# A change to a kernel

A Trainium2 kernel in raw Bass. Each change is traced through the code before it is run; then its result is given, and at the end why.

## The inputs

From the reference program:

~~~python
D_MODEL = 1024
BATCH = 1
SEQ = 1024
DEPTH = 1
DEC_BATCH = 8
DEC_SEQ = 4
PAST_LEN = 1024
PAGE_SIZE = 128
D_MIX = D_MODEL
MLA_HEADS = 8
QK_NOPE_DIM = 64
QK_ROPE_DIM = 32
QK_HEAD_DIM = QK_NOPE_DIM + QK_ROPE_DIM
V_HEAD_DIM = 64
Q_LORA_RANK = 256
KV_LORA_RANK = 128
MLA_WIDTH = MLA_HEADS * V_HEAD_DIM
RET_HEADS = 8
RET_DK = 64
RET_DV = 64
RET_WIDTH = RET_HEADS * RET_DV
RET_CHUNK = 128
ROPE_THETA = 10000.0
QUERY_BLOCK = 128
IN_SIZES = (Q_LORA_RANK, KV_LORA_RANK, QK_ROPE_DIM, RET_HEADS * RET_DK, RET_HEADS * RET_DK, RET_HEADS * RET_DV, RET_WIDTH)
D_IN = sum(IN_SIZES)
PEER_KEYS = 128
PEER_EXPERTS = PEER_KEYS * PEER_KEYS
PEER_HEADS = 8
PEER_QDIM = 256
PEER_TOPK = 16
PEER_BLOCK = 256
EPS = 1e-6
kernel_name = "hymba_mla_retnet_peer_step"
_drawn_inputs = setup_inputs
def setup_inputs(seed: int = 0) -> dict:
    key = jax.random.key(seed)
    ks = jax.random.split(key, 24)
    n_pages = PAST_LEN // PAGE_SIZE
    n_used = DEC_BATCH * n_pages
    n_pool = n_used + n_used // 4
    def nrm(k, shape, scale):
        return jax.random.normal(k, shape, jnp.float32) * scale
    def gain(k, shape):
        return 1.0 + 0.02 * jax.random.normal(k, shape, jnp.float32)
    page_table = jax.random.permutation(ks[0], n_pool)[:n_used].reshape(DEC_BATCH, n_pages).astype(jnp.int32)
    return {
        'x_prompt': nrm(ks[1], (BATCH, SEQ, D_MODEL), 1.0),
        'x_sample': nrm(ks[2], (DEC_BATCH, DEC_SEQ, D_MODEL), 1.0),
        'cache_kv_latent': nrm(ks[3], (DEPTH, n_pool, PAGE_SIZE, KV_LORA_RANK), 1.0),
        'cache_k_rope': nrm(ks[4], (DEPTH, n_pool, PAGE_SIZE, QK_ROPE_DIM), 1.0),
        'state_ret': nrm(ks[5], (DEPTH, DEC_BATCH, RET_HEADS, RET_DK, RET_DV), 0.5),
        'page_table': page_table,
        'attn_norm_w': gain(ks[6], (DEPTH, D_MODEL)),
        'w_in': nrm(ks[7], (DEPTH, D_MODEL, D_IN), D_MODEL ** -0.5),
        'q_a_norm_w': gain(ks[8], (DEPTH, Q_LORA_RANK)),
        'w_uq': nrm(ks[9], (DEPTH, Q_LORA_RANK, MLA_HEADS * QK_HEAD_DIM), Q_LORA_RANK ** -0.5),
        'q_norm_w': gain(ks[10], (DEPTH, QK_HEAD_DIM)),
        'kv_a_norm_w': gain(ks[11], (DEPTH, KV_LORA_RANK)),
        'w_ukv': nrm(ks[12], (DEPTH, KV_LORA_RANK, MLA_HEADS * (QK_NOPE_DIM + V_HEAD_DIM)), KV_LORA_RANK ** -0.5),
        'k_norm_w': gain(ks[13], (DEPTH, QK_HEAD_DIM)),
        'ret_norm_w': gain(ks[14], (DEPTH, RET_WIDTH)),
        'w_o': nrm(ks[15], (DEPTH, D_MIX, D_MODEL), D_MIX ** -0.5),
        'ffn_norm_w': gain(ks[16], (DEPTH, D_MODEL)),
        'w_peer_q': nrm(ks[17], (DEPTH, D_MODEL, PEER_HEADS * PEER_QDIM), D_MODEL ** -0.5),
        'peer_sub_keys1': nrm(ks[18], (DEPTH, PEER_KEYS, PEER_QDIM // 2), (PEER_QDIM // 2) ** -0.5),
        'peer_sub_keys2': nrm(ks[19], (DEPTH, PEER_KEYS, PEER_QDIM // 2), (PEER_QDIM // 2) ** -0.5),
        'peer_u': nrm(ks[20], (DEPTH, PEER_EXPERTS, D_MODEL), D_MODEL ** -0.5),
        'peer_v': nrm(ks[21], (DEPTH, PEER_EXPERTS, D_MODEL), 0.3),
    }
def setup_inputs(seed=0):
    import zlib
    import numpy as np
    out = dict(_drawn_inputs(seed))
    spreads = {}
    factors = {'q_a_norm_w': 8.0,
     'q_norm_w': 7.205,
     'k_norm_w': 8.0,
     'ret_norm_w': 3.692,
     'ffn_norm_w': 2.708}
    for name, (base, spread) in spreads.items():
        noise = np.random.default_rng([zlib.crc32(name.encode()), seed]).standard_normal(out[name].shape)
        drawn = base * np.exp(spread * noise) if base else spread * noise
        out[name] = __import__('jax').numpy.asarray(drawn.astype(out[name].dtype))
    for name, factor in factors.items():
        out[name] = (out[name] * factor).astype(out[name].dtype)
    return out
~~~

## The kernel

This version passes the check below. Parts that the changes do not touch are left out, as marked.

~~~python
from contextlib import ExitStack
import concourse.bass as bass
from concourse import mybir
ALU = mybir.AluOpType
ACT = mybir.ActivationFunctionType
F32 = mybir.dt.float32
I32 = mybir.dt.int32
U32 = mybir.dt.uint32
AX_X = mybir.AxisListType.X
P = 128
D = 1024
DC = D // P
TILES = 8
ST = 32
SEQS, STEPS = 8, 4
PAGES = 8
H = 8
NOPE, ROPE = 64, 32
QK = NOPE + ROPE
QR, KVR = 256, 128
LAT = QR + KVR + ROPE
K = 16
SLOTS = H * K
GROUPS, GS = 4, 32
U_RING, V_RING = 8, 9
PIECE = 256
N_IN, N_LAT, N_O, N_PQ = 10, 2, 4, 8
O_0 = N_IN + N_LAT
# ... lines 29 to 31 left out
B_TILES = (2, 3)
# ... lines 33 to 35 left out
SCALE = QK ** -0.5
LOWEST = -3.0e38
class Steps:
    def __init__(self, eng, sem):
        self.eng, self.sem, self.n, self.last = eng, sem, 0, None
    def done(self, instruction):
        instruction.then_inc(self.sem, 1)
        self.n += 1
        self.last = (self.sem, self.n)
    def raises(self, instruction, sem, value):
        instruction.then_inc(sem, 1)
        self.last = (sem, value)
    def wait(self, behind=0):
        if self.last is None:
            return
        sem, value = self.last
        if behind:
            assert sem is self.sem
            if value > behind:
                self.eng.wait_ge(sem, value - behind)
# ... lines 56 to 85 left out
def in_order(t):
    return S_TILE + 1 if t == TILES else t + (t > S_TILE)
# ... lines 88 to 113 left out
def wide_no(t, j):
    return WIDE_NO[t, j]
def square_no(t, j):
    return SQUARE_NO[t, j]
def over(ap, axis, shape):
    return ap.unsqueeze(axis).to_broadcast(shape)
# ... lines 120 to 126 stand in the diff
                        R_sample):
    with ExitStack() as ctx:
        mix_rows = nc.dram_tensor("mix_rows", (ST, D), F32).ap()
        pair_rows = nc.dram_tensor("pair_rows", (P, D), F32).ap()
        def sb(name, shape, dt=F32):
            return ctx.enter_context(nc.sbuf_tensor(name, shape, dt))
        def sem(name):
            return ctx.enter_context(nc.semaphore(name))
        ps = ctx.enter_context(nc.psum_tensor("ps", [P, 8, 512], F32))
        acc = ps[:, 0:2, :]
        def bank(i, n=P, w=512):
            return ps[0:n, 2 + i, 0:w]
        ident = sb("ident", [P, P])
        attn_wc = sb("attn_wc", [P, DC])
        qa_wc = sb("qa_wc", [P, 2])
        q_wb = sb("q_wb", [P, QK])
        k_wb = sb("k_wb", [P, QK])
        kva_wb = sb("kva_wb", [P, KVR])
# ... lines 145 to 158 stand in the diff
        ss = sb("ss", [P, 4])
        lat = sb("lat", [P, LAT])
        latn = sb("latn", [P, QR + KVR])
        latT = sb("latT", [P, 3, P])
        kT = sb("kT", [P, H, D])
        vN = sb("vN", [P, TILES, 512])
        qT = sb("qT", [P, H, P])
        rq = qT[:, 0:4, :].rearrange("p h q -> p (h q)")
        rk = qT[:, 4:8, :].rearrange("p h q -> p (h q)")
        rv = sb("rv", [P, 512])
        th = sb("th", [P, 512])
        R = sb("R", [P, 4, 64])
        root_x = sb("root_x", [P, 16])
        root_y = sb("root_y", [P, 16])
        root_t = sb("root_t", [P, 16])
        ms8 = sb("ms8", [P, 16])
        mx = sb("mx", [P, H])
# ... lines 176 to 185 left out
        place_p = sb("place_p", [P, P])
        place_s = sb("place_s", [ST, P])
        spread = sb("spread", [ST, P])
# ... lines 189 to 197 left out
        kd = arena[:, 3328:3840]
        sqk = xT[:, :, :].rearrange("p c q -> p (c q)")[:, 0:512]
        inT = xT
        inT_s = arena[:, 0:1024].rearrange("p (h i) -> p h i", h=H)
        osq = sqk
        oret = mix[:, 512:1024]
        rqT = mix[:, 0:512].rearrange("p (r q) -> p r q", r=4)
        rkT = mix[:, 512:1024].rearrange("p (r q) -> p r q", r=4)
        scores = arena[:, 0:2048].rearrange("p (b k) -> p b k", b=2)
# ... lines 207 to 216 left out
        codesT = sb("codesT", [P, 2, SLOTS], U32)
        coefT = sb("coefT", [P, 2, GS])
        Z = sb("Z", [P, GS * GS])
        h_cur = sb("h_cur", [P, D])
# ... lines 221 to 229 stand in the diff
                return wbuf[:, b].rearrange("p c n -> p (c n)")
            ring = (u_ring, v_ring)[(b - 2) // 4]
            at = 2 * ((b - 2) % 4)
            return ring[:, at:at + 2, :].rearrange("p a d -> p (a d)")
# ... lines 234 to 255 left out
        BATCH = 4
        spare_k = kT[:, :, 512:1024]
        spare_v = vN[:, 4:8, :].rearrange("p t c -> p (t c)")
        def of_s(t, one, other):
            return one if t == TILES else other
# ... lines 261 to 305 left out
        prob = arena[:, 1152:2180]
        pT = arena[:, 2304:3456]
# ... lines 308 to 314 stand in the diff
            return spare_k[:, 2 * (b % BATCH) + j // 4, (j % 4) * KVR:(j % 4 + 1) * KVR]
        first_in = sem("first_in")
        const_in = sem("const_in")
        const_set = sem("const_set")
        tile_in = sem("tile_in")
# ... lines 320 to 322 left out
        vec = sem("vector_steps")
        act_s = sem("scalar_steps")
        squares = sem("squares")
        wide_ready = sem("wide_ready")
# ... lines 327 to 330 left out
        lat_stored = sem("lat_stored")
        latT_ps = sem("latT_ps")
        latT_ready = sem("latT_ready")
        th_ready = sem("th_ready")
        rg_ready = sem("rg_ready")
# ... lines 336 to 343 stand in the diff
        kT_ps = sem("kT_ps")
        qT_ready = sem("qT_ready")
        kT_ready = sem("kT_ready")
        rT_ps = sem("rT_ps")
# ... lines 348 to 354 stand in the diff
        scores_ps = sem("scores_ps")
        scores_ready = sem("scores_ready")
# ... lines 357 to 369 left out
        h_moved = sem("h_moved")
# ... lines 371 to 373 left out
        gelu_done = sem("gelu_done")
        coefT_done = sem("coefT_done")
# ... lines 376 to 430 left out
        sT_ready = sem("sT_ready")
# ... lines 432 to 436 left out
        s_pT_b = sem("s_pT_b")
        s_o_ps = sem("s_o_ps")
# ... lines 439 to 445 stand in the diff
        OUT = [4, 4, 4, 2, 2, 2]
# ... lines 447 to 455 left out
        PEER = [[2, 2], [2, 2], [2, 1], [2, 2], [2, 2], [1, 2], [2, 2], [1, 2], [2, 2]]
        TURN_OVER = 4
        def sites():
            bounds = []
            for t in range(TILES + 1):
                at = (t - 1) * SLOTS + sum(sum(two) for two in PEER[TURN_OVER:])
# ... lines 462 to 471 left out
        class Pace:
            def __init__(self, stretch):
                self.stretch, self.bounds, self.step, self.at = stretch, sites(), 0, 0
            def __call__(self):
                upto = self.bounds[self.step]
# ... lines 477 to 482 left out
        def group_no(t, g):
            return GROUPS * t + g
        block = ctx.enter_context(nc.Block())
        @block.sync
        def _(sp):
# ... lines 488 to 494 stand in the diff
                    sp.dma_start(mix[0:ST], mix_rows).then_inc(s_mix_in, 16)
# ... lines 496 to 502 stand in the diff
                    return
                loaded.add((t, w))
                b, _, held = PIECE_HOME[t, w]
                if held:
                    sp.wait_ge(piece_done, PIECE_AT[held] + 1)
                n = {N_IN: 2 * 768, N_IN + 1: 2 * 512}.get(w, DC * PIECE)
                sp.dma_start(piece_of(t, w)[:, 0:n], weights[w][:, 0:n]).then_inc(w_in_buf[b], 16)
            def store_latents(t, latent, pe, n):
# ... lines 511 to 519 stand in the diff
                    if t in HOSTS and w in (6, 8):
# ... lines 521 to 523 left out
                if t == 0:
                    for w in range(O_0, O_0 + 8):
                        load_piece(0, w)
                if t in GUESTS:
                    load_pair(t)
# ... lines 529 to 553 stand in the diff
                for w in range(O_0 + 2, PQ_0 + 2):
                    load_piece(t, w)
# ... lines 556 to 564 left out
            def load_guest(g):
                sp.wait_ge(dot_done, (g - 2) * SLOTS)
# ... lines 567 to 570 left out
            def load_pair(t):
                sp.wait_ge(piece_done, PIECE_AT[t - 1, PIECES - 1] + 1)
                sp.wait_ge(pair_out, 32 * (GUESTS.index(t) + 1))
# ... lines 574 to 614 left out
            def load_pages_tables(i):
                sp.wait_ge(scores_ready, H * B_TILES[i] + 5)
                sp.dma_start(rpages, rope_pages).then_inc(s_pages_in, 16)
                sp.wait_ge(lat_stored, 32 * (S_TILE + 2))
# ... lines 619 to 621 left out
            def store_states():
# ... lines 623 to 627 left out
                sp.dma_start(mix_rows[:, 512:1024], th[0:ST]).then_inc(s_mix_out, 16)
            load_tile(0)
            for dst, src in ((ident, eye), (attn_wc, attn_w)):
                sp.dma_start(dst[:], src).then_inc(first_in, 16)
            for w in range(2):
# ... lines 633 to 641 stand in the diff
            for w in range(O_0, PIECES):
                load_piece(TILES, w)
                if w == O_0 + 3:
                    store_y(TILES - 2)
            sp.dma_start(R_prompt.rearrange("(r h) k v -> (h k) r v", h=2), R[:]).then_inc(R_stored, 16)
# ... lines 647 to 649 left out
            sp.wait_ge(lat_stored, 32 * (TILES + 1))
# ... lines 651 to 655 left out
        def _(pool):
            pool.iota(iota16[:], [[1, K]], channel_multiplier=0, allow_small_or_imprecise_dtypes=True).then_inc(const_set, 1)
            pool.memset(Z[:], 0.0).then_inc(const_set, 1)
            def u_rows(t, k):
                i = t * SLOTS + k
                if i == 0:
                    pool.wait_ge(first_codes, 1)
                    pool.wait_ge(piece_done, PIECE_AT[0, O_0 + 3] + 1)
                elif i == K:
                    pool.wait_ge(handed, 1)
                elif k % GS == 0:
                    pool.wait_ge(handed, group_no(t, k // GS) + 1)
# ... lines 668 to 673 left out
            def v_rows(t, g, j):
                v = t * SLOTS + g * GS + j
                if v == 0:
                    pool.wait_ge(piece_done, PIECE_AT[0, O_0 + 7] + 1)
                if v >= V_RING:
                    pool.wait_ge(v_done, v - V_RING + 1)
                at = g * GS + (j if t == TILES else (j % 4) * 8 + j // 4)
# ... lines 681 to 697 left out
        def _(pe):
# ... lines 699 to 706 left out
            def v_round(t, g, r):
                if g == 0 and r == 0:
                    set_acc(t)
                if r == 0:
                    pe.wait_ge(Z_ready, group_no(t, g) + 1)
                last = r >= 14 and g == (0 if t == TILES else GROUPS - 1)
                for half in range(2):
                    for j in range(2 * r, 2 * r + 2):
                        c = j % 4
                        v = t * SLOTS + g * GS + j
                        at = (j if t == TILES else 8 * c + j // 4) * GS
# ... lines 718 to 723 left out
            def turn(t, j, src, n):
                if t == TILES and j == 1:
                    pe.wait_ge(s_mix_in, 16)
                else:
                    pe.wait_ge(wide_ready, wide_no(t, j))
# ... lines 729 to 750 left out
            def turn_guest(t):
                pe.wait_ge(g_x_ready, HOSTS.index(t) + 1)
# ... lines 753 to 755 left out
            def guest_piece(t, w):
                if w == 0:
                    pe.wait_ge(g_xT_b, HOSTS.index(t) + 1)
# ... lines 759 to 778 left out
            def project_all(t, n, slots):
# ... lines 780 to 785 left out
                for w in range(N_IN):
# ... lines 787 to 790 left out
                    if t in HOSTS and w == 0:
                        pe.wait_ge(g_xT_a, HOSTS.index(t) + 1)
# ... lines 793 to 813 left out
            def latents(t, n):
                pe.wait_ge(lat_ready, in_order(t) + 1)
# ... lines 816 to 825 left out
            def queries(t, n):
# ... lines 827 to 830 left out
                pe.wait_ge(latT_ready, in_order(t) + 1)
# ... lines 832 to 837 left out
                mm.then_inc(piece_done, 1)
# ... lines 839 to 845 stand in the diff
                for h in range(H):
# ... lines 847 to 853 stand in the diff
            def retention_inner(t, n):
                pe.wait_ge(rT_ready, in_order(t) + 1)
                rqT_, rkT_ = of_s(t, (rqT_s, rkT_s), (rqT, rkT))
                for h in range(H):
                    a = 64 * (h % 2)
                    mm = pe.matmul(ps[0:n, 2 + (0, 5)[h % 2], (h // 2) * P:(h // 2) * P + n],
                                   rkT_[a:a + 64, h // 2, 0:n], rqT_[a:a + 64, h // 2, 0:n], start=True, stop=True)
                mm.then_inc(inner_ps, 1)
# ... lines 862 to 869 stand in the diff
                weights_landed(t, N_IN + 1)
                pe.wait_ge(rotated, in_order(t) + 1)
                uk, uv = ukv_of(t)
                pe.matmul(bank(3), latT[:, 2, :], uk, start=True, stop=True)
                mm = pe.matmul(bank(4), latT[:, 2, :], uv, start=True, stop=True)
# ... lines 875 to 880 stand in the diff
                retention_inner(t, P)
# ... lines 882 to 899 stand in the diff
            def attention(t, s):
                if s < H:
                    if s == 0:
                        pe.wait_ge(o_taken, in_order(t) + 1)
                        pe.wait_ge(qT_ready, t + 1)
                        pe.wait_ge(kT_ready, t + 1)
                    else:
# ... lines 907 to 913 stand in the diff
                    if s >= 2:
# ... lines 915 to 1015 left out
            def batch_softmax(i, slots):
                pe.wait_ge(sT_ready, i + 1)
# ... lines 1018 to 1020 left out
                pe.transpose(ps[:, 5, 304:304 + STEPS], sT[0:STEPS, PAGES].rearrange("p b c -> p (b c)"),
                             ident[0:STEPS, 0:STEPS]).then_inc(s_ps, 1)
# ... lines 1023 to 1026 left out
                pe.transpose(ps[0:STEPS, 5, 0:P], prob[:, 1024:1028], ident[:]).then_inc(s_pT_ps, 1)
# ... lines 1028 to 1040 left out
                pe.transpose(ps[:, 5, 2 * P:3 * P], ol[:, :], ident[:]).then_inc(s_oT_ps, 1)
            def sample_batch(i, slots):
# ... lines 1043 to 1045 left out
                pe.wait_ge(wide_ready, wide_no(t, 1))
# ... lines 1047 to 1064 left out
            def sample_mixer(slots):
                t, n = TILES, ST
                pe.wait_ge(wide_ready, wide_no(S_TILE, 1))
# ... lines 1068 to 1072 left out
                pe.wait_ge(rg_ready, in_order(t) + 1)
# ... lines 1074 to 1078 left out
                pe.transpose(ps[0:64, 4, 0:32], kp2n[0:n, :], ident[0:n, 0:n]).then_inc(s_q_ps, 1)
# ... lines 1080 to 1104 left out
                for h in range(H):
# ... lines 1106 to 1109 left out
                    if h == 0:
                        pe.wait_ge(inner_ready, in_order(t) + 1)
# ... lines 1112 to 1115 left out
                pe.wait_ge(o_taken, in_order(t) + 1)
# ... lines 1117 to 1143 left out
        def _(act):
            own = Steps(act, act_s)
# ... lines 1146 to 1152 stand in the diff
                    act.wait_ge(Zs_set, 1)
                elif group_no(t, g) >= 1:
                    act.wait_ge(v_done, group_no(t, g) * GS)
# ... lines 1156 to 1164 left out
            def put_y(t):
                act.wait_ge(v_done, min((t + 1) * SLOTS, TILES * SLOTS + GS))
# ... lines 1167 to 1190 left out
            def square_sum(src, n, width, at, wide=junk):
                own.wait()
                out = wide if width == D else junk_lat
                return act.activation(out[0:n, 0:width], src, ACT.Square, accum_out=ss[0:n, at:at + 1])
            def norm_in(t, n):
# ... lines 1196 to 1202 stand in the diff
            def norm_guest(g):
                act.wait_ge(g_x_in, 16 * (GUESTS.index(g) + 1))
# ... lines 1205 to 1207 left out
            def guest_turned(t):
                act.wait_ge(g_turned, HOSTS.index(t) + 1)
# ... lines 1210 to 1215 left out
            def take_guest_pieces(t, i):
# ... lines 1217 to 1221 left out
                elif i < 4:
                    if i == 3:
                        act.wait_ge(pair_out, 32 * HOSTS.index(t) + 32)
# ... lines 1225 to 1228 left out
            def lat_squares(t, n):
# ... lines 1230 to 1233 left out
                if t:
                    act.wait_ge(lat_stored, 32 * in_order(t))
# ... lines 1236 to 1272 left out
            def qkv(t):
                own.done(q_squares(t, P))
                if t in B_TILES:
                    act.wait_ge(kv_ps, B_TILES.index(t) + 1)
# ... lines 1277 to 1289 left out
            def retention(t, n, banks):
                act.wait_ge(rT_ps, in_order(t) + 1)
                own.wait()
                rqT_, rkT_ = of_s(t, (rqT_s, rkT_s), (rqT, rkT))
                if t == TILES:
# ... lines 1295 to 1301 stand in the diff
                    w = (t + 1) * P
                    own.raises(act.activation(scores[:, s % 2, 0:w], scores[:, s % 2, 0:w], ACT.Exp, bias=nb[:, s:s + 1],
                                              scale=SCALE, accum_out=sums[:, s:s + 1]), prob_ready, H * t + s + 1)
# ... lines 1305 to 1437 left out
            def batch_softmax(i, slots):
# ... lines 1439 to 1447 left out
                act.wait_ge(y_stored, 16 * (B_TILES[i] - 1))
                own.raises(act.activation(pT[:, 0:512], ps[:, 6, :], ACT.Copy), s_pT_a, i + 1)
                slots()
            def sample_batch(i, slots):
                first, end = BATCH * i, BATCH * (i + 1)
                act.wait_ge(y_stored, 16 * (B_TILES[i] - 1))
                if B_TILES[i] in HOSTS:
                    act.wait_ge(pair_out, 32 * (HOSTS.index(B_TILES[i]) + 1))
# ... lines 1456 to 1501 left out
        def _(dve):
            own = Steps(dve, vec)
            def do(instruction_of, *args, behind=0, **kwargs):
                own.wait(behind)
                own.done(instruction_of(*args, **kwargs))
            def do_signal(sem_, value, instruction_of, *args, behind=0, **kwargs):
                own.wait(behind)
                own.raises(instruction_of(*args, **kwargs), sem_, value)
# ... lines 1510 to 1517 left out
            def make_coefs(t, g):
                at = slice(g * GS, (g + 1) * GS)
# ... lines 1520 to 1527 stand in the diff
                u = u_ring[:, i % U_RING, :]
                dve.tensor_tensor_reduce(u, u, xn[:, t % 2], 1.0, 0.0, ALU.mult, ALU.add,
                                         dots[:, k:k + 1]).then_inc(dot_done, 1)
# ... lines 1531 to 1537 left out
            def hand_numbers(t, g):
                if t >= 2 and g == 0:
                    dve.wait_ge(v_done, SLOTS * (t - 1))
                at = slice(g * GS, (g + 1) * GS)
                do_signal(handed, group_no(t, g) + 1, dve.transpose, codesT[:, t % 2, at], codes[:, t % 2, at])
            def hand_sample():
# ... lines 1544 to 1550 left out
                dve.wait_ge(v_done, SLOTS * (t - 1))
# ... lines 1552 to 1559 left out
            def norm_in(t, n):
                dve.wait_ge(squares, square_no(t, 1))
                at = of_s(t, 1, 0)
# ... lines 1563 to 1573 left out
            def rotate(dst, src, cos, sin, tmp, shape, signal=None):
                half = shape[-1] // 2
# ... lines 1576 to 1582 left out
            def heads(ap, d=64):
                return ap.rearrange("p (h d) -> p h d", d=d)
            def half(ap, a):
                return ap.rearrange("p (r a) d -> p a r d", a=2)[:, a]
            def rotate_retention(t, n, w, b, dst, signal=None):
                if t in GUESTS:
                    dve.wait_ge(pair_in, 16 * (GUESTS.index(t) + 1))
# ... lines 1590 to 1598 left out
            def latents(t, n):
# ... lines 1600 to 1603 left out
                if t:
                    dve.wait_ge(lat_stored, 32 * in_order(t))
# ... lines 1606 to 1608 left out
            def latents_turned(t, n):
                dve.wait_ge(latT_ps, in_order(t) + 1)
# ... lines 1611 to 1624 left out
            def rotated_key(dst, n):
                rows = rope_s if n == ST else rope_t
                do(dve.tensor_tensor, kpw[0:n], lat[0:n, QR + KVR:], k_wb[0:n, NOPE:], ALU.mult)
                rotate(dst.unsqueeze(1), kpw[0:n].unsqueeze(1), rows[0:n, 0:32].unsqueeze(1),
# ... lines 1629 to 1634 stand in the diff
                do(dve.tensor_reduce, ms8[:, 8:16], heads(sqk), AX_X, ALU.add)
                do(dve.tensor_scalar, ms8[:, 8:16], ms8[:, 8:16], ss[:, 3:4], None, ALU.add)
                do(dve.tensor_scalar, root_x[:, 0:16], ms8[:], 1.0 / QK, EPS, ALU.mult, ALU.add)
# ... lines 1638 to 1662 left out
            def group_root(o):
# ... lines 1664 to 1666 left out
                do(dve.tensor_tensor, heads(o), heads(o), over(root_y[0:n, 0:8], 2, [n, H, 64]), ALU.mult)
            def group_gate(o):
                do(dve.tensor_tensor, o, o, ret_wb[:], ALU.mult)
# ... lines 1670 to 1696 stand in the diff
                    dve.wait_ge(probT_ps, H * t + h + 1)
# ... lines 1698 to 1702 left out
                if s == H + 1:
                    dve.wait_ge(pv_ps, H * (t + 1))
                    do(dve.reciprocal, sums[:], sums[:])
                    do_signal(wide_ready, wide_no(t, 1), dve.tensor_tensor, heads(mix[:, 0:512]), heads(bank(4)),
# ... lines 1707 to 1713 stand in the diff
                dve.wait_ge(piece_done, PIECE_AT[t, O_0 + 3] + 1)
                do_signal(h_ready, t + 1, dve.tensor_tensor, resid[0:n, 512:], resid[0:n, 512:], bank(3, n), ALU.add)
            def norm_ffn(t, n):
# ... lines 1717 to 1727 stand in the diff
                    do(dve.max, values[:, 0:8], src, behind=i)
                for values, indices, src, copy in sets:
                    do(dve.max_index, indices[:, 0:8], values[:, 0:8], src, behind=b)
# ... lines 1731 to 1796 left out
            def project(t, n, slots):
                def head_before(h):
# ... lines 1799 to 1805 stand in the diff
                    dve.wait_ge(g_turned, HOSTS.index(t) + 1)
                    do_signal(g_xT_a, HOSTS.index(t) + 1, dve.tensor_tensor, xT_of(t + 1)[:, 0:4], heads(bank(2), P),
                              over(attn_wc[:, 0:4], 2, [P, 4, P]), ALU.mult)
# ... lines 1809 to 1812 left out
                if t == 0:
                    dve.wait_ge(const_in, 16 * N_CONST)
# ... lines 1815 to 1833 left out
            def gate(t, n):
                dve.wait_ge(th_ready, in_order(t) + 1)
# ... lines 1836 to 1841 left out
            def prompt_front(t, slots):
                project(t, P, slots)
                qkv(t, slots)
                slots()
# ... lines 1846 to 1852 stand in the diff
                slots()
# ... lines 1854 to 1894 left out
            def sample_retention(slots):
                t, n = TILES, ST
                dve.wait_ge(inner_ps, in_order(t) + 1)
# ... lines 1898 to 1928 left out
                dve.wait_ge(o_ps, in_order(t) + 1)
# ... lines 1930 to 1936 left out
            def pages_keys(b):
# ... lines 1938 to 1941 left out
                raw, k3, tmp = (heads(a, ROPE) for a in (raw_rows[b % BATCH], kp, kpt))
# ... lines 1943 to 1946 left out
            def key_sums(b, slots):
                c = b % BATCH
                for j in range(PAGES + 1):
# ... lines 1950 to 1954 left out
                    do_signal(kn_taken, m + 1, dve.tensor_reduce, ss_k[0:n, c, j * 8:(j + 1) * 8], heads(sqn[m % 2][0:n, :]), AX_X, ALU.add)
                pages = ss_k[:, c, 0:64].rearrange("p (j h) -> p j h", j=PAGES)
# ... lines 1957 to 1962 stand in the diff
                ry = root_s[1].rearrange("p (b c) -> p b c", b=BATCH)
# ... lines 1964 to 1969 left out
            def batch_softmax(i, slots):
# ... lines 1971 to 1979 left out
                dve.wait_ge(y_stored, 16 * (B_TILES[i] - 1))
# ... lines 1981 to 2054 left out
def shape_constants():
    import numpy as np
    f = np.float32
    def rope(pos, width):
        half = width // 2
        inv = (f(10000.0) ** (-np.arange(half, dtype=f) / f(half))).astype(f)
        ang = pos.astype(f)[:, None] * inv[None, :]
        c, s = np.cos(ang).astype(f), np.sin(ang).astype(f)
        return np.concatenate([c, c, -s, s], 1)
# ... lines 2064 to 2071 stand in the diff
        i = np.arange(c, dtype=f)
        diff = i[None, :] - i[:, None]
        return np.where(diff[None] >= 0, np.exp(lg[:, None, None] * np.maximum(diff, 0)[None]), 0).astype(f)
# ... lines 2075 to 2080 left out
    within = inner(STEPS)
    s_in = np.zeros((ST, H, ST), f)
    for b in range(SEQS):
# ... lines 2084 to 2091 stand in the diff
        s_same=same, eye=np.eye(P),
        place_rows=np.eye(P)[:, [32 * (i % 4) + i // 4 for i in range(P)]],
        place_new=np.array([[float(i // 32 == n % 4 and i % 32 == n // 4) for i in range(P)] for n in range(ST)]),
        spread_new=np.tile(np.eye(ST), (1, 4)),
    )
    return {k: np.ascontiguousarray(v, dtype=f) for k, v in out.items()}
def kernel(x_prompt, x_sample, cache_kv_latent, cache_k_rope, state_ret, page_table, attn_norm_w, w_in,
# ... lines 2099 to 2117 left out
    ins = dict(
# ... lines 2119 to 2125 left out
        ret_w=np.asarray(ret_norm_w)[0], ffn_w=np.asarray(ffn_norm_w)[0],
# ... lines 2127 to 2145 left out
~~~

## The check

Each version is built for the chip and then run in the instruction-level simulator with its race detector on. The run must end, and the outputs must be finite and agree with the reference within bounds. A version can fail by a data race, a semaphore race, a deadlock, NaN or inf, wrong values, a read of memory that it has not written, or a refusal by the build. The simulator fills memory that was never written with NaN and refuses most reads of bytes that still belong to an earlier tile.

## Change 1, to the kernel above

~~~diff
--- before.py
+++ after.py
@@ -120,7 +120,7 @@
 def hybrid_decoder_step(nc, x_prompt, x_sample, cache_latent, cache_rope, state, page_table,
                         attn_w, weights, qa_w, q_w, kva_w, w_ukT, k_w, ret_w,
                         ffn_w, keys1T, keys2T, up_rows, down_rows,
-                        rope_rows, rope_pages, mask_rows, mask_new, decay_in, decay_cross, decay_k,
+                        rope_rows, rope_pages, causal_rows, mask_new, upto_rows, decay_out, decay_k,
                         decay_state, s_decay_in, s_decay_cross, s_decay_k, s_decay_state, s_same,
                         eye, place_rows, place_new, spread_new,
                         y_prompt, y_sample, lat_prompt, pe_prompt, R_prompt, lat_sample, pe_sample,
@@ -145,14 +145,17 @@
         ret_wb = sb("ret_wb", [P, 512])
         k1T = sb("k1T", [P, P])
         k2T = sb("k2T", [P, P])
-        dec_cross = sb("dec_cross", [P, H])
+        dec_out = sb("dec_out", [P, H])
+        causal = sb("causal", [P, P])
+        upto = sb("upto", [P, P])
+        none = causal[:, 0:1]
         dec_k = sb("dec_k", [P, H])
         dec_state = sb("dec_state", [P, 4])
         iota16 = sb("iota16", [P, K])
         ptab = sb("ptab", [1, SEQS * PAGES], I32)
         resid = sb("resid", [P, D])
         rope_t = sb("rope_t", [P, 192])
-        table = sb("table", [P, D])
+        ffn_wb = sb("ffn_wb", [P, D])
         wbuf = sb("wbuf", [P, 2, DC, PIECE])
         xT = sb("xT", [P, DC, P])
         mix = sb("mix", [P, D])
@@ -221,9 +224,6 @@
         codes = sb("codes", [P, 2, SLOTS], U32)
         gates = sb("gates", [P, 2, SLOTS])
         dots = sb("dots", [P, SLOTS])
-        gelus = sb("gelus", [P, SLOTS])
-        coefs = sb("coefs", [P, SLOTS])
-        dec_in = table[:, :].rearrange("p (h i) -> p h i", h=H)
         def piece_of(t, w):
             b = PIECE_HOME[t, w][0]
             if b < 2:
@@ -308,7 +308,7 @@
         sqn = [pT[:, 0:512], pT[:, 512:1024]]
         ss_k = arena[:, 3456:3744].rearrange("p (b c) -> p b c", b=BATCH)
         kpw8 = arena[:, 3744:4000]
-        root_s = (table[:, 0:288], table[:, 288:576], table[:, 576:864])
+        root_s = (lat[:, 0:288], latn[:, 0:288], th[:, 0:288])
         mla_s = qflat[0:ST, 0:512]
         Zs = kT[:, 0]
         def page(b, j):
@@ -336,8 +336,6 @@
         rotated = sem("rotated")
         kd_ready = sem("kd_ready")
         raw_ready = sem("raw_ready")
-        mask_in = sem("mask_in")
-        ffn_in = sem("ffn_in")
         v_ready = sem("v_ready")
         qk_ready = sem("qk_ready")
         qT_ps = sem("qT_ps")
@@ -348,7 +346,7 @@
         rT_ready = sem("rT_ready")
         inner_ps = sem("inner_ps")
         inner_ready = sem("inner_ready")
-        cross_ps = sem("cross_ps")
+        state_ps = sem("state_ps")
         R_ready = sem("R_ready")
         o_ps = sem("o_ps")
         o_taken = sem("o_taken")
@@ -439,7 +437,7 @@
         s_o = sem("s_o")
         s_oT_ps = sem("s_oT_ps")
         s_oT = sem("s_oT")
-        N_CONST = 14
+        N_CONST = 17
         PROJECT = [3, 3, 4, 4, 3, 3]
         QKV = [3, 2, 3, 3, 2, 2]
         ATTEND = [4] * H + [5, 5]
@@ -488,7 +486,6 @@
             def load_tile(t):
                 if t:
                     sp.wait_ge(h_moved, t)
-                    sp.wait_ge(wide_ready, wide_no(t - 1, 2))
                 if t == TILES:
                     sp.dma_start(resid[0:ST], x_sample).then_inc(tile_in, 16)
                     sp.wait_ge(s_mix_out, 16 * 2)
@@ -496,7 +493,6 @@
                     return
                 sp.dma_start(resid[:], x_prompt[t * P:(t + 1) * P, :]).then_inc(tile_in, 16)
                 sp.dma_start(rope_t[:], rope_rows[t * P:(t + 1) * P, :]).then_inc(tile_in, 16)
-                sp.dma_start(table[:], decay_in).then_inc(tile_in, 16)
             loaded = set()
             def load_piece(t, w):
                 if (t, w) in loaded:
@@ -511,9 +507,6 @@
                 sp.wait_ge(lat_ready, in_order(t) + 1)
                 sp.dma_start(latent, latn[0:n, QR:QR + KVR]).then_inc(lat_stored, 16)
                 sp.dma_start(pe, lat[0:n, QR + KVR:LAT]).then_inc(lat_stored, 16)
-            def load_mask(t):
-                sp.wait_ge(inner_ready, in_order(t) + 1)
-                sp.dma_start(table[:, 0:(t + 1) * P], mask_rows[:, (TILES - 1 - t) * P:TILES * P]).then_inc(mask_in, 16)
             def front(t):
                 for w in range(N_IN if t in GUESTS else 0 if t else 2, O_0):
                     load_piece(t, w)
@@ -529,25 +522,15 @@
                 if t >= 2:
                     store_y(t - 2)
                 store_latents(t, lat_prompt[t * P:(t + 1) * P, :], pe_prompt[t * P:(t + 1) * P, :], P)
-                load_mask(t)
                 if t == S_TILE:
                     load_piece(TILES, N_IN)
                     store_latents(TILES, lat_sample, pe_sample, ST)
                 if t in B_TILES:
                     load_pages_tables(B_TILES.index(t))
                 load_piece(t, O_0)
-                if t == B_TILES[0]:
-                    load_piece(t, O_0 + 1)
-                if t in B_TILES:
-                    sp.wait_ge(sT_ready, B_TILES.index(t) + 1)
-                    sp.dma_start(table[:], ffn_w.partition_broadcast(P)).then_inc(ffn_in, 16)
-                if t != B_TILES[0]:
-                    load_piece(t, O_0 + 1)
+                load_piece(t, O_0 + 1)
                 if t == S_TILE:
                     store_states()
-                if t not in B_TILES:
-                    sp.wait_ge(scores_ready, H * (t + 1))
-                    sp.dma_start(table[:], ffn_w.partition_broadcast(P)).then_inc(ffn_in, 16)
                 if t == B_TILES[-1]:
                     sp.wait_ge(s_mla_taken, 1)
                     sp.dma_start(mix_rows[:, 0:512], mla_s).then_inc(s_mix_out, 16)
@@ -633,9 +616,10 @@
                 load_piece(0, w)
             for dst, src in ((kva_wb, kva_w.partition_broadcast(P)), (qa_wc, qa_w),
                              (q_wb, q_w.partition_broadcast(P)), (k_wb, k_w.partition_broadcast(P)),
-                             (ret_wb, ret_w.partition_broadcast(P)), (dec_cross, decay_cross), (dec_k, decay_k),
+                             (ret_wb, ret_w.partition_broadcast(P)), (dec_out, decay_out), (dec_k, decay_k),
                              (dec_state, decay_state), (k1T, keys1T), (k2T, keys2T), (ptab, page_table),
-                             (place_p, place_rows), (place_s, place_new), (spread, spread_new)):
+                             (place_p, place_rows), (place_s, place_new), (spread, spread_new),
+                             (causal, causal_rows), (upto, upto_rows), (ffn_wb, ffn_w.partition_broadcast(P))):
                 sp.dma_start(dst[:], src).then_inc(const_in, 16)
             for t in range(TILES):
                 front(t)
@@ -839,7 +823,6 @@
             def heads_turn(t):
                 pe.wait_ge(qk_ready, t + 1)
                 pe.wait_ge(inner_ready, in_order(t) + 1)
-                pe.wait_ge(R_ready, t + 2)
                 for h in range(H):
                     mm = pe.transpose(ps[0:QK, 2 + (0, 5)[h // 4], (h % 4) * P:(h % 4 + 1) * P], qbuf[:, h, :], ident[:])
                 mm.then_inc(qT_ps, 1)
@@ -847,7 +830,7 @@
                     mm = pe.transpose(ps[0:QK, 2 + (3, 4)[h // 4], (h % 4) * P:(h % 4 + 1) * P], kbuf[:, h, :], ident[:])
                 mm.then_inc(kT_ps, 1)
             def retention_turn(t, n, banks):
-                for src, b in zip((rq, rk), banks):
+                for src, b in zip((rq, of_s(t, rk, kd)), banks):
                     for r in range(4):
                         mm = pe.transpose(ps[:, 2 + b, r * P:r * P + n], src[0:n, r * P:(r + 1) * P], ident[0:n, 0:n])
                 mm.then_inc(rT_ps, 1)
@@ -862,8 +845,12 @@
             def retention_out(t, n):
                 pe.wait_ge(inner_ready, in_order(t) + 1)
                 for h in range(H):
-                    mm = pe.matmul(ps[0:n, 3, h * 64:(h + 1) * 64], (inT if n == P else inT_s)[0:n, h, 0:n], rv[0:n, h * 64:(h + 1) * 64],
-                                   start=True, stop=True)
+                    a, at = 64 * (h % 2), 256 * (h % 2) + (h // 2) * 64
+                    out = ps[0:n, 3, h * 64:(h + 1) * 64] if t == TILES else ps[:, 3 + h % 2, at:at + 64]
+                    mm = pe.matmul(out, (inT if n == P else inT_s)[0:n, h, 0:n], rv[0:n, h * 64:(h + 1) * 64],
+                                   start=True, stop=(t == TILES))
+                    if t < TILES:
+                        mm = pe.matmul(out, rqT[a:a + 64, h // 2, :], R[a:a + 64, h // 2, :], start=False, stop=True)
                 mm.then_inc(o_ps, 1)
             def qkv_and_retention(t, slots):
                 queries(t, P)
@@ -875,6 +862,7 @@
                 mm.then_inc(kv_ps if t in B_TILES else piece_done, 1)
                 slots()
                 pe.wait_ge(rg_ready, in_order(t) + 1)
+                pe.wait_ge(kd_ready, t + 1)
                 retention_turn(t, P, (5, 0))
                 slots()
                 slots()
@@ -882,18 +870,13 @@
                 slots()
                 pe.wait_ge(raw_ready, t + 1)
                 pe.wait_ge(v_ready, t + 1)
-                pe.wait_ge(R_ready, t + 1)
-                pe.wait_ge(kd_ready, t + 1)
                 for h in range(H):
                     a = 64 * (h % 2)
-                    pe.matmul(ps[:, 4 + h % 2, (h // 2) * 64:(h // 2 + 1) * 64], rqT[a:a + 64, h // 2, :], R[a:a + 64, h // 2, :],
-                              start=True, stop=True)
-                for h in range(H):
-                    a = 64 * (h % 2)
-                    mm = pe.matmul(ps[a:a + 64, 6, (h // 2) * 64:(h // 2 + 1) * 64], kd[:, h * 64:(h + 1) * 64],
+                    mm = pe.matmul(ps[a:a + 64, 4, (h // 2) * 64:(h // 2 + 1) * 64], kd[:, h * 64:(h + 1) * 64],
                                    rv[:, h * 64:(h + 1) * 64], start=True, stop=True)
-                mm.then_inc(cross_ps, 1)
-                slots()
+                mm.then_inc(state_ps, 1)
+                slots()
+                pe.wait_ge(R_ready, 2 * t + 1)
                 retention_out(t, P)
                 heads_turn(t)
                 slots()
@@ -907,7 +890,8 @@
                         pe.wait_ge(scores_ready, H * t + s)
                     for c in range(0, (t + 1) * P, 512):
                         e = min(c + 512, (t + 1) * P)
-                        mm = pe.matmul(ps[:, 2 + c // 512, 0:e - c], qT[0:QK, s, :], kT[0:QK, s, c:e], start=True, stop=True)
+                        mm = pe.matmul(ps[:, 2 + c // 512, 0:e - c], qT[0:QK, s, :], kT[0:QK, s, c:e], start=True, stop=(e <= t * P))
+                    mm = pe.matmul(ps[:, 2 + t // 4, (t % 4) * P:(t % 4 + 1) * P], ident[:], causal[:], start=False, stop=True)
                     mm.then_inc(scores_ps, 1)
                 if 1 <= s <= H:
                     pe.wait_ge(prob_ready, H * t + s)
@@ -1146,7 +1130,7 @@
             def gelu(t, g):
                 act.wait_ge(dot_done, t * SLOTS + (g + 1) * GS)
                 at = slice(g * GS, (g + 1) * GS)
-                act.activation(gelus[:, at], dots[:, at], ACT.Gelu).then_inc(gelu_done, 1)
+                act.activation(dots[:, at], dots[:, at], ACT.Gelu).then_inc(gelu_done, 1)
             def make_Z(t, g):
                 act.wait_ge(coefT_done, group_no(t, g) + 1)
                 if t == TILES:
@@ -1196,7 +1180,7 @@
                 if t == TILES:
                     act.wait_ge(s_const_in, 16 * 9)
                 else:
-                    act.wait_ge(tile_in, 48 * (t + 1))
+                    act.wait_ge(tile_in, 32 * (t + 1))
                     if t >= 3:
                         act.wait_ge(y_stored, 16 * (t - 2))
                 own.raises(square_sum(of_s(t, x_s, resid)[0:n, :], n, D, of_s(t, 1, 0), of_s(t, xn_s, junk)), squares, square_no(t, 1))
@@ -1295,7 +1279,7 @@
                     act.wait_ge(acc_set, S_TILE)
                 src = [ps[:, 2 + b, :].rearrange("p (r q) -> p r q", r=4)[:, :, 0:n] for b in banks]
                 own.done(act.activation(rqT_[:, :, 0:n], src[0], ACT.Copy))
-                own.raises(act.activation(rkT_[:, :, 0:n], src[1], ACT.Copy, scale=0.125), rT_ready, in_order(t) + 1)
+                own.raises(act.activation(rkT_[:, :, 0:n], src[1], ACT.Copy, scale=of_s(t, 0.125, 1.0)), rT_ready, in_order(t) + 1)
             def attention(t, s):
                 if s < H:
                     act.wait_ge(scores_ready, H * t + s + 1)
@@ -1520,8 +1504,8 @@
                 dve.wait_ge(gelu_done, group_no(t, g) + 1)
                 if group_no(t, g) >= 2:
                     dve.wait_ge(Z_ready, group_no(t, g) - 1)
-                do(dve.tensor_tensor, coefs[:, at], gelus[:, at], gates[:, t % 2, at], ALU.mult)
-                do_signal(coefT_done, group_no(t, g) + 1, dve.transpose, coefT[:, g % 2], coefs[:, at])
+                do(dve.tensor_tensor, dots[:, at], dots[:, at], gates[:, t % 2, at], ALU.mult)
+                do_signal(coefT_done, group_no(t, g) + 1, dve.transpose, coefT[:, g % 2], dots[:, at])
             def dot(t, k):
                 i = t * SLOTS + k
                 dve.wait_ge(u_in[i % U_RING], 16 * (i // U_RING + 1))
@@ -1629,6 +1613,8 @@
                        rows[0:n, 32:64].unsqueeze(1), sqq[0:n, 512:544].unsqueeze(1), [n, 1, 32])
             def qkv(t, slots):
                 do_signal(kd_ready, t + 1, dve.tensor_tensor, heads(kd), heads(rk[:]), over(dec_k[:], 2, [P, H, 64]), ALU.mult)
+                if t:
+                    do_signal(R_ready, 2 * t + 1, dve.tensor_tensor, R[:], R[:], over(dec_state[:], 2, [P, 4, 64]), ALU.mult)
                 slots()
                 dve.wait_ge(squares, square_no(t, 3))
                 do(dve.tensor_reduce, ms8[:, 0:8], heads(sqq, QK), AX_X, ALU.add)
@@ -1670,27 +1656,22 @@
                 do(dve.tensor_tensor, o, o, th[:], ALU.mult)
             def retention_decay(t):
                 dve.wait_ge(inner_ps, in_order(t) + 1)
-                do(dve.tensor_tensor, half(inT, 0), heads(bank(0), P), half(dec_in, 0), ALU.mult)
-                do_signal(inner_ready, in_order(t) + 1, dve.tensor_tensor, half(inT, 1), heads(bank(5), P), half(dec_in, 1), ALU.mult)
-            def retention_state(t):
-                dve.wait_ge(cross_ps, t + 1)
-                for a in range(2):
-                    do(dve.tensor_tensor, half(heads(oret), a), heads(bank(2 + a, P, 256)),
-                       over(dec_cross[:].rearrange("p (r a) -> p a r", a=2)[:, a], 2, [P, 4, 64]), ALU.mult)
-                do(dve.tensor_tensor, R[:], R[:], over(dec_state[:], 2, [P, 4, 64]), ALU.mult)
-                do_signal(R_ready, t + 2, dve.tensor_tensor, R[:], R[:], heads(bank(4, P, 256)), ALU.add)
+                do(dve.tensor_tensor, half(inT, 0), heads(bank(0), P), over(upto[:], 1, [P, 4, P]), ALU.mult)
+                do_signal(inner_ready, in_order(t) + 1, dve.tensor_tensor, half(inT, 1), heads(bank(5), P), over(upto[:], 1, [P, 4, P]), ALU.mult)
             def retention_sum(t):
                 dve.wait_ge(o_ps, in_order(t) + 1)
-                do_signal(o_taken, in_order(t) + 1, dve.tensor_tensor, oret, bank(1), oret, ALU.add)
+                decay = dec_out[:].rearrange("p (r a) -> p a r", a=2)
+                do(dve.tensor_tensor, half(heads(oret), 0), heads(ps[:, 3, 0:256]), over(decay[:, 0], 2, [P, 4, 64]), ALU.mult)
+                do_signal(o_taken, in_order(t) + 1, dve.tensor_tensor, half(heads(oret), 1), heads(ps[:, 4, 256:512]), over(decay[:, 1], 2, [P, 4, 64]), ALU.mult, behind=1)
+                dve.wait_ge(state_ps, t + 1)
+                do_signal(R_ready, 2 * t + 2, dve.tensor_tensor, R[:], R[:], heads(bank(2, P, 256)), ALU.add)
             def attention(t, s):
-                if s == 0:
-                    dve.wait_ge(mask_in, 16 * (t + 1))
                 if s < H:
                     dve.wait_ge(scores_ps, H * t + s + 1)
                     own.wait()
                     w = (t + 1) * P
-                    own.done(dve.tensor_tensor_reduce(scores[:, s % 2, 0:w], ps[:, 2:4, :].rearrange("p a b -> p (a b)")[:, 0:w], table[:, 0:w],
-                       1.0, LOWEST, ALU.add, ALU.max, mx[:, s:s + 1]))
+                    raw = ps[:, 2:4, :].rearrange("p a b -> p (a b)")[:, 0:w]
+                    own.done(dve.tensor_tensor_reduce(scores[:, s % 2, 0:w], raw, none[:, 0:1].to_broadcast([P, w]), 1.0, LOWEST, ALU.add, ALU.max, mx[:, s:s + 1]))
                     do_signal(scores_ready, H * t + s + 1, dve.tensor_scalar, nb[:, s:s + 1], mx[:, s:s + 1], -SCALE, None, ALU.mult)
                 if 1 <= s <= H and t >= 4:
                     h = s - 1
@@ -1707,7 +1688,7 @@
                               over(sums[:], 2, [P, H, 64]), ALU.mult)
             def out(t, n, slots):
                 if t == TILES:
-                    dve.wait_ge(tile_in, 48 * TILES + 16)
+                    dve.wait_ge(tile_in, 32 * TILES + 16)
                 dve.wait_ge(piece_done, PIECE_AT[t, O_0 + 1] + 1)
                 do(dve.tensor_tensor, resid[0:n, 0:512], resid[0:n, 0:512], bank(2, n), ALU.add)
                 slots()
@@ -1717,11 +1698,10 @@
                 dve.wait_ge(squares, square_no(t, 4))
                 do(dve.tensor_scalar, root_x[0:n, 0:1], ss[0:n, 0:1], 1.0 / D, EPS, ALU.mult, ALU.add)
                 root(n, 1)
-                dve.wait_ge(ffn_in, 16 * min(t + 1, TILES))
                 if t in HOSTS:
                     dve.wait_ge(pair_out, 32 * (HOSTS.index(t) + 1))
                 do_signal(wide_ready, wide_no(t, 2), dve.scalar_tensor_tensor, out=xn[0:n, t % 2], in0=resid[0:n],
-                          scalar=root_y[0:n, 0:1], in1=table[0:n], op0=ALU.mult, op1=ALU.mult)
+                          scalar=root_y[0:n, 0:1], in1=ffn_wb[0:n], op0=ALU.mult, op1=ALU.mult)
             def top16(sets):
                 b = len(sets) - 1
                 for i, (values, indices, src, copy) in enumerate(sets):
@@ -1799,7 +1779,7 @@
                     if t:
                         peer(t - 1, h, P, lambda: None)
                 if t in GUESTS:
-                    dve.wait_ge(tile_in, 48 * (t + 1))
+                    dve.wait_ge(tile_in, 32 * (t + 1))
                 else:
                     turned_copy(t, 0, n, attn_wc)
                 if t in HOSTS:
@@ -1846,7 +1826,6 @@
                 keys(t)
                 slots()
                 retention_decay(t)
-                retention_state(t)
                 slots()
                 retention_sum(t)
                 keys_turned(t)
@@ -1957,6 +1936,7 @@
                 do(dve.tensor_tensor, pages, pages, over(ss_raw[:, b % 2], 2, [P, PAGES, H]), ALU.add)
             def scores_scaled(i):
                 new = ss_k[0:STEPS, :, 64:72]
+                dve.wait_ge(lat_stored, 32 * (in_order(B_TILES[i]) + 1))
                 do(dve.tensor_tensor, new, new, ss_new[0:STEPS, 32 * i:32 * i + 32].rearrange("p (b h) -> p b h", b=BATCH), ALU.add)
                 do(dve.tensor_scalar, root_s[0][:], ss_k.rearrange("p b c -> p (b c)"), 1.0 / QK, EPS, ALU.mult, ALU.add)
                 root(P, 288, root_s)
@@ -2064,8 +2044,8 @@
     pos = np.concatenate([np.arange(TILES * P), TILES * P + np.tile(np.arange(STEPS), SEQS)])
     rope_rows = np.concatenate([rope(pos, ROPE), rope(pos, 64)], 1)
     rope_pages = rope(np.arange(PAGES * P), ROPE).reshape(PAGES, P, 64).transpose(1, 0, 2)
-    q, c = np.arange(P)[:, None], np.arange((2 * TILES - 1) * P)[None, :]
-    mask_rows = np.where(c - (TILES - 1) * P <= q, 0.0, -1e30).astype(f)
+    q, c = np.arange(P)[:, None], np.arange(P)[None, :]
+    causal_rows = np.where(c <= q, 0.0, -1e30).astype(f)
     mask_new = np.where(np.arange(STEPS)[None, :] <= (np.arange(P) % STEPS)[:, None], 0.0, -1e30).astype(f)
     lg = np.log1p(-np.power(f(2.0), f(-5.0) - np.arange(H, dtype=f))).astype(f)
     def inner(c):
@@ -2084,8 +2064,8 @@
         r = slice(b * STEPS, (b + 1) * STEPS)
         s_in[r, :, r] = within.transpose(1, 0, 2)
     out = dict(
-        rope_rows=rope_rows, rope_pages=rope_pages, mask_rows=mask_rows, mask_new=mask_new,
-        decay_in=inner(P).transpose(1, 0, 2), decay_cross=np.exp(lg[None] * (i[:, None] + 1)),
+        rope_rows=rope_rows, rope_pages=rope_pages, causal_rows=causal_rows, mask_new=mask_new,
+        upto_rows=(q <= c), decay_out=np.exp(lg[None] * (i[:, None] + 1 - P)),
         decay_k=np.exp(lg[None] * (P - 1 - i[:, None])) * f(0.125), decay_state=pairs(np.exp(lg * P)),
         s_decay_in=s_in.reshape(ST, H * ST), s_decay_cross=np.exp(lg[None, :, None] * (s[:, None, None] + 1)) * same[:, None, :],
         s_decay_k=np.exp(lg[None] * (STEPS - 1 - s[:, None])) * f(0.125), s_decay_state=pairs(np.exp(lg * STEPS)),
~~~

### Trace

1. Hunks in order.
 - Parameters: `mask_rows`, `decay_in`, `decay_cross` become `causal_rows`, `upto_rows`, `decay_out`.
 - SBUF: `dec_cross` becomes `dec_out`, `causal` and `upto` are new, `table` becomes `ffn_wb`. `gelus`, `coefs` and the `dec_in` view go.
 - `root_s` moves from `table` to `lat`, `latn`, `th`.
 - Semaphores: `mask_in` and `ffn_in` go, `cross_ps` becomes `state_ps`, `N_CONST` goes 14 to 17.
 - SP: `load_tile` loses the wait on `wide_no(t - 1, 2)` and the table load. `load_mask` and the ffn loads go.
 - PE: `kd` is transposed instead of `rk`, the state goes to `ps[:, 4, 0:256]`, retention accumulates in banks 3 and 4, and the mask becomes a matmul. `heads_turn` loses its `R_ready` wait.
 - ACT: in-place Gelu, `tile_in` at 32 per tile, `rT` scale.
 - DVE: coefficients in `dots`, R decayed in `qkv`, `retention_state` merged into `retention_sum`, broadcast zero in the score reduction, a new `lat_stored` wait.
 - Constants on the host.

2. Space. `gelus` and `coefs` free 2 x 512 bytes per partition; `causal` and `upto` take 2 x 512. The net is 0.

3. Constants. The list held 14 entries and gains 3, giving 17. DVE's `const_in, 16 * N_CONST` at t=0 covers `upto`, `dec_out` and `ffn_wb`. PE reads `causal` only after `o_taken`, which DVE raises after that wait.

4. Retention arithmetic. `kd` carries 0.125·λ^(127-j). The mask `q <= c`, with j on partitions and i free, keeps j <= i. The output factor is λ^(i+1-128), so the inner term is λ^(i-j). The cross term reads R already scaled by λ^128, giving λ^(i+1). For head 0, λ^-127 is about 56, so nothing overflows. `of_s(t, rk, kd)` keeps `rk` for the sample, with scale 0.125. The values agree.

5. `R_ready` counts. The old t=0 wait needed 1, so one increment precedes it; its line is left out. t=0: wait 1, add makes 2. t=1: decay makes 3, wait 3, add makes 4. t=7: decay 15, wait 15, add 16. Each value has one increment. The decay of tile t follows `o_ps` of tile t-1 on DVE, so PE has finished reading R.

6. PE waits `kd_ready` earlier now. Could that cycle? DVE's first instruction in `qkv` is the `kd` product, ahead of any wait on squares or PE's later work. It needs only rotated `rk`. No cycle appears.

7. Banks. Head h writes `ps[:, 3 + h % 2, ...]`: even heads bank 3 columns 0:256, odd heads bank 4 columns 256:512. Does `start=True` in bank 4 destroy the state at 0:256? The Trainium skill's PSUM page says that flag clears written bits, not data, so the finished state stays. Each head's pair of matmuls is adjacent, so no other start falls between its start and its accumulation.

8. `heads_turn` without `R_ready` writes banks 2, 7 and then 5, 6. Banks 2 and 7 were read by the decay, covered by `inner_ready`. Banks 5 and 6 held the key and value projections, covered by `raw_ready` and `v_ready`. The state in bank 4 is not touched there. Attention writes banks 2 and 3 after `o_taken`.

9. `behind=1` on the second half of `retention_sum`. The previous instruction is a `do`, so `last` is on `vec` and the assertion `sem is self.sem` holds. The two halves write disjoint columns. `o_taken` comes from the second; VectorE's queue is strict FIFO per the PSUM page, and the following R update waits on `o_taken`. The printed ACT code signals two copies by the second in the same way for `rT_ready`. `oret` overlaps `rkT`, but `o_ps` is later than the inner products that read it.

10. Mask matmul. t=0: columns 0:128 with `stop=False`, then identity times `causal` on 0:128. t=3: e=512 > 384, then bank 2 columns 384:512. t=7: chunk 0 stops (512 <= 896), chunk 512 stays open, then bank 3 columns 384:512. The addition hits set bits. `stop` has no observable effect on hardware by the PSUM page, so the open columns read correctly there. `none` is column 0 of `causal`, where 0 <= q always, hence 0.

11. `dots` in place. Gelu waits `dot_done`; the product waits `gelu_done`; the transpose raises `coefT_done`, and DVE's next `do` waits for it. A dot of the next tile on the same columns is far later on DVE.

12. `root_s`. The latent store reads `latn[:, 256:384]`, which overlaps `latn[:, 0:288]`. The new wait `32 * (in_order(B_TILES[i]) + 1)` closes that. The stored rope part starts at column 384 of `lat`, beyond 288. `th` should be spent once the tile's mix is ready, and PE's sample batch waits `wide_no(t, 1)`; the lines that use `th` last are partly left out.

13. `tile_in`: two loads of 16 each, so 32 per tile, and 256 + 16 for the sample. Changed waits match.

14. `load_tile` now has only `sp.wait_ge(h_moved, t)` before `sp.dma_start(resid[:], ...)`. The removed wait named the instruction in `norm_ffn` that raises `wide_no(t, 2)`. What does that instruction read? `in0=resid[0:n]` and `in1=table[0:n]`. So the old wait protected `resid` as well as `table`; moving the weights to `ffn_wb` frees only one of the two.

15. Does `h_moved` cover this read? `out` ends with `h_ready`, and `norm_ffn` is printed whole: it waits squares 4, computes the root and raises wide 2. Neither raises `h_moved`. Its raising line is left out. By name it marks the copy of `resid` to `h_cur`, which needs only `h_ready` and a free `h_cur`, not the normalized product. If ACT does that copy beside its squares, DVE still has the root steps and a full row read to do when the count arrives.

16. Could earlier SP waits cover it? The printed run loads `range(O_0 + 2, PQ_0 + 2)`. With two `wbuf` homes those would reuse output pieces, whose completion does not imply `wide_no(t, 2)`. Loading `PQ_0 + 2` would wait for `PQ_0`, which does. The position of `load_tile(t + 1)` after that loop is left out. The `rope_t` load is safer: its readers precede `h_ready`.

17. Weighing. Arithmetic, banks, counts and in-place buffers close. The exposed access is the DMA into `resid` against the DVE read in `norm_ffn`: no printed line orders them after the change. If the removed wait was needed for `table`, it was needed for `resid`, since one instruction reads both. Left-out lines for `h_moved` or SP order could still close it. The forecast is a data race on `resid`, held with moderate confidence.

Verdict before the run: it fails with a data race (chance of passing: 45 in 100).

### Result

The version failed with a data race.

~~~text
RaceCondition: Single-core race (core 0)
READ(resid) without proper synchronization with prior op WRITE(resid) that updates tile_in to 48, but this READ only waited on tile_in >= 32. The prior op is SDMA packets on HWDGE queue of SP (qSPDynamicHW) engines 0,1,2,3,4,5,6,7,8,9,10,11,12,13,14,15 (#43 on engine 0).
Prior Instruction I-107 :  SP DMACopy wait:S[h_moved]>=1 out=[dt.float32@resid_set:[[1024, 128], [1, 1024]]] in=[dt.float32@x_prompt_set+131072:[[1024, 128], [1, 1024]]] queue=qSPDynamicHW mode=Copy oob_is_err=True cce_op=AluOpType.bypass single_packet=False ant_dge_precooked=True  update:S[tile_in]+=16
Current Instruction I-21599 : DVE TensorScalarPtr wait:S[vector_steps]>=110 out=[dt.float32@xn_set:[[2048, 128], [1, 1024]]] in=[dt.float32@resid_set:[[1024, 128], [1, 1024]], dt.float32@root_y_set:[[16, 128], [1, 1]], dt.float32@ffn_wb_set:[[1024, 128], [1, 1024]]] op0=AluOpType.mult reverse0=False op1=AluOpType.mult reverse1=False apply_transpose=False is_tensor_scalar_addr=False is_scalar_tensor_tensor=True is_tensor_tensor_scan=False negate_second_output=False  update:S[wide_ready]++1
~~~

## Trying a fix

Steps 14, 15 and 17 found this fault. I-107 is the `resid` load of tile 1, which waits only `h_moved` >= 1; I-21599 is the product in `norm_ffn` that raises `wide_ready`. Nothing orders that load behind this read. The removed wait on `wide_no(t - 1, 2)` supplied the order, so it has to return.

~~~diff
--- before.py
+++ after.py
@@ -487,4 +487,5 @@
                 if t:
                     sp.wait_ge(h_moved, t)
+                    sp.wait_ge(wide_ready, wide_no(t - 1, 2))
                 if t == TILES:
                     sp.dma_start(resid[0:ST], x_sample).then_inc(tile_in, 16)
~~~

The restored wait puts the load of `resid` behind the product that reads it, for every tile and for the sample. The product no longer waits for any table load, so the wait adds no cycle that the passing kernel lacked. The remaining risk is a second fault that the first one hid: the new `root_s` homes, whose last users are partly left out, the open accumulation in the mask matmul, or the `behind=1` half of `retention_sum`. Chance of passing: 72 in 100.

The patched version passed the check.

The run confirms that the restored wait removes the reported race, in the simulator and not on a chip. It cures the fault. It gives up the deletion of that one wait, and with it an earlier issue of the `resid` load. SP also issues the `rope_t` load behind it. Loading `rope_t` before the wait might avoid that order, but this was not run, and the lines that read `rope_t` are partly left out. The hunks that the forecast names as risks passed together and were not tested alone.

## Why change 1 failed

The deciding rule is on the Trainium skill's page "Trainium Architecture — The Big Picture": engines are ordered only by semaphores, and unsynchronized access to the same memory is a real hazard. Before the change, SP waited for the increment that the normalizing instruction itself raises, which protected both of its wide inputs. A chip would be exposed too: `xn` for tile 0 could hold rows of tile 1. Whether the timing would ever meet was not run.

The trace in hindsight. Steps 14 and 15 decided it: step 14 saw that the removed wait protected `resid` as well as `table`, and step 15 that `norm_ffn` raises no `h_moved`.

Steps 15 and 16 rested on the left-out raise of `h_moved` and on unseen SP order and piece homes; the result settles both doubts, since nothing there ordered the pair. Step 5's first `R_ready` increment and step 12's last use of `th` also rested on left-out lines. The patched version keeps both arrangements, and no fault was reported there.

To carry over. When a buffer is split off and a wait that guarded its refill is removed, list every operand of the instruction that raised that semaphore, and check that each other buffer that a DMA behind the wait overwrites is still ordered after all of its readers, by a wait of its own or by another that implies it.
